# A change to a kernel

A Trainium2 kernel in Tile. Each change is traced through the code before it is run; then its result is given, and at the end why.

## The inputs

From the reference program:

~~~python
D_MODEL = 1024
BATCH = 1
SEQ = 1024
DEPTH = 1
HEAD_DIM = 64
FOX_HEADS = 8
FOX_WIDTH = FOX_HEADS * HEAD_DIM
DIFF_HEADS = 4
DIFF_QK_DIM = 64
DIFF_V_DIM = 2 * DIFF_QK_DIM
DIFF_WIDTH = DIFF_HEADS * DIFF_V_DIM
MIX_WIDTH = FOX_WIDTH + DIFF_WIDTH
D_FF = ((8 * D_MODEL + 767) // 768) * 256
BLOCK_Q = 128
EPS = 1e-6
NEG_INF = -1e30
SPLIT_SIZES = (
    FOX_WIDTH,
    FOX_WIDTH,
    FOX_WIDTH,
    FOX_HEADS,
    2 * DIFF_HEADS * DIFF_QK_DIM,
    2 * DIFF_HEADS * DIFF_QK_DIM,
    DIFF_WIDTH,
)
IN_WIDTH = sum(SPLIT_SIZES)
MIX_WIDTH_2 = D_MODEL
POOL_WIDTH = MIX_WIDTH_2 // 2
POOL_WINDOWS = (2, 4, 8, 16)
N_POOL_GROUPS = len(POOL_WINDOWS)
POOL_GROUP = POOL_WIDTH // N_POOL_GROUPS
NA_WIDTH = MIX_WIDTH_2 - POOL_WIDTH
NA_HEAD_DIM = 64
NA_HEADS = NA_WIDTH // NA_HEAD_DIM
GRID_W = 64
WIN_ROWS = 8
WIN_COLS = 16
COL_BLOCK = 16
COL_BAND = 2 * WIN_COLS
N_COL_BLOCKS = GRID_W // COL_BLOCK
D_FF_2 = 4 * D_MODEL
IN_WIDTH_2 = POOL_WIDTH + 3 * NA_WIDTH
def setup_inputs(seed=0):
    out = dict(first_inputs(seed))
    for name, value in second_inputs(seed + 1).items():
        if name != "x":
            out[name + "_2"] = value
    return out
def setup_inputs(seed=0):
    import zlib
    import numpy as np
    out = dict(_drawn_inputs(seed))
    spreads = {}
    factors = {'lambda_k1': 3.017,
     'lambda_q2': 3.182,
     'diff_norm_g': 4.685,
     'ffn_norm_g': 4.048,
     'norm_mix_g_2': 4.786,
     'norm_mlp_g_2': 3.349,
     'final_g_2': 2.875}
    for name, (base, spread) in spreads.items():
        noise = np.random.default_rng([zlib.crc32(name.encode()), seed]).standard_normal(out[name].shape)
        drawn = base * np.exp(spread * noise) if base else spread * noise
        out[name] = __import__('jax').numpy.asarray(drawn.astype(out[name].dtype))
    for name, factor in factors.items():
        out[name] = (out[name] * factor).astype(out[name].dtype)
    return out
~~~

## The kernel

This version passes the check below. Parts that the changes do not touch are left out, as marked.

~~~python
from contextlib import ExitStack
import numpy as np
import concourse.bass as bass
import concourse.tile as tile
from concourse import mybir
from concourse.masks import make_identity
from concourse._compat import with_exitstack
F32 = mybir.dt.float32
F32R = mybir.dt.float32r
AF = mybir.ActivationFunctionType
ALU = mybir.AluOpType
PSUM = bass.MemoryType.PSUM
DRAM = bass.MemoryType.DRAM
P = 128
NT = 8
NK = 8
S = 1024
EPS = 1e-6
NEG = -1e30
LAM_INIT = 0.2
BIG = 3.0e38
LAG = 2
# ... lines 23 to 27 left out
def f32(ap):
    return ap.bitcast(F32)
class Weights:
    def __init__(self, k, raw_pool, depth):
        self.k, self.raw_pool, self.depth = k, raw_pool, depth
        self.todo, self.loaded = [], []
        self.pool_low = False
    def add(self, aps):
        self.todo += aps
    def prefetch(self, depth=None):
        while self.todo and len(self.loaded) < (depth or self.depth):
            ap = self.todo.pop(0)
            n = ap.shape[-1]
            raw = self.raw_pool.tile([P, 2112], F32, tag="raw", name="raw")
            self.k.nc.sync.dma_start(raw[:, :n], ap)
            self.loaded.append((raw, n))
    def raw_piece(self):
        self.prefetch(1)
        raw, n = self.loaded.pop(0)
        self.prefetch()
        return raw[:, :n]
    def ring(self, *pools):
        self.slots = [p for p, n in pools for _ in range(n)]
    def get(self):
        self.prefetch(1)
        raw, n = self.loaded.pop(0)
        out, m = [], n // 2
        for k in range(2):
            pool = self.slots.pop(0)
            self.slots.append(pool)
            h = pool.tile([P, max(m, 1024)], F32R, tag="wh", name="wh")
            l = pool.tile([P, max(m, 1024)], F32R, tag="wl", name="wl")
            self.k.split(h[:, :m], l[:, :m], raw[:, k * m:(k + 1) * m], self.pool_low)
            out.append((h[:, :m], l[:, :m]))
        self.prefetch()
        return out
class Kern:
    def __init__(self, tc, ctx, a):
        self.tc, self.nc, self.a = tc, tc.nc, a
        nc = self.nc
        self.const = ctx.enter_context(tc.tile_pool(name="const", bufs=1))
        self.raw = ctx.enter_context(tc.tile_pool(name="rawp", bufs=2))
        self.sm = ctx.enter_context(tc.tile_pool(name="small", bufs=8))
        self.ps = ctx.enter_context(tc.tile_pool(name="ps", bufs=4, space=PSUM))
        self.dram = ctx.enter_context(tc.tile_pool(name="scr", bufs=1, space=DRAM))
        self.ident = self.const.tile([P, P], F32, name="ident")
        make_identity(nc, self.ident)
        self.mhalf = self.const.tile([P, 1], F32, name="mhalf")
        nc.vector.memset(self.mhalf, -0.5)
        self.w = Weights(self, self.raw, 2)
    def one(self):
        return self.ps.tile([P, 512], F32, tag="one", name="one", bufs=8)
    def stat(self, n=1):
        return self.sm.tile([P, n], F32, tag=f"st{n}", name="st")
    def split(self, h, l, src, pool=False):
        self.nc.scalar.activation(h, src, AF.Copy)
        (self.nc.gpsimd if pool else self.nc.vector).tensor_tensor(l, src, f32(h), ALU.subtract)
    def rstd(self, ss, width, pool=False):
        v = self.stat()
        (self.nc.gpsimd if pool else self.nc.vector).tensor_scalar(v, ss, 1.0 / width, EPS, ALU.mult, ALU.add)
        r = self.stat()
        self.nc.gpsimd.tensor_tensor(r, v, self.mhalf, ALU.pow)
        return r
    def rms(self, y, x, g, out=None, width=1024):
        ss = self.stat()
        self.nc.scalar.activation(y, x, AF.Square, accum_out=ss)
        r = self.rstd(ss, width)
        self.nc.vector.scalar_tensor_tensor(y if out is None else out, x, r, g, ALU.mult, ALU.mult)
    def gain(self, pool, i, name):
        g = pool.tile([P, 1024], F32, tag=name, name=name, bufs=1)
        self.nc.sync.dma_start(g, self.a["gains"][i:i + 1, :].partition_broadcast(P))
        return g
    def to_act(self, y, t):
        nc = self.nc
        actH, actL = self.act
        for b in range(2):
            ps = self.one()
            for j in range(4):
                k = 4 * b + j
                nc.tensor.transpose(ps[:, j * P:(j + 1) * P], y[:, k * P:(k + 1) * P], self.ident)
            v = ps.rearrange("p (k t) -> p k t", t=P)
            self.split(actH[:, 4 * b:4 * b + 4, t * P:(t + 1) * P],
                       actL[:, 4 * b:4 * b + 4, t * P:(t + 1) * P], v)
    def act_tiles(self, pool):
        aH = pool.tile([P, NK, S], F32R, name="actH")
        aL = pool.tile([P, NK, S], F32R, name="actL")
        self.act = (aH, aL)
        return aH, aL
    def proj_T(self, ps, w, cols, half, part=None):
        aH, aL = self.act
        n = 0
        for j in range(2):
            wH, wL = (y.rearrange("p (k c) -> p k c", k=4) for y in w[j])
            for w_, ac in ((wH, aH), (wH, aL), (wL, aH)):
                for k in range(4):
                    if part is None or n // 8 == part:
                        self.nc.tensor.matmul(ps, lhsT=w_[:, k, cols:cols + P],
                                              rhs=ac[:, 4 * j + k, half * 512:half * 512 + 512],
                                              start=(n == 0), stop=(n == 23))
                    n += 1
    def proj_tok(self, ps, w, t):
        aH, aL = self.act
        n = 0
        for j in range(2):
            wH, wL = (y.rearrange("p (k c) -> p k c", k=4) for y in w[j])
            for w_, ac in ((wH, aH), (wL, aH), (wH, aL)):
                for k in range(4):
                    self.nc.tensor.matmul(ps, lhsT=ac[:, 4 * j + k, t * P:(t + 1) * P], rhs=w_[:, k, :],
                                          start=(n == 0), stop=(n == 23))
                    n += 1
# ... lines 138 to 157 left out
        def one():
            nonlocal fd, nf
            g, c = fill.pop(0)
            g()
            fd += c
            nf += 1
# ... lines 164 to 199 left out
    def load_qk(self, pool, qd, kd, hd, bufs):
        nc = self.nc
        qh = pool.tile([P, S], F32R, tag="qh", name="qh", bufs=bufs)
        ql = pool.tile([P, S], F32R, tag="ql", name="ql", bufs=bufs)
        khl = pool.tile([P, S], F32R, tag="khl", name="khl", bufs=bufs)
        e = slice(hd * 64, (hd + 1) * 64)
        for j in range(2):
            h = slice(j * 64, (j + 1) * 64)
            nc.sync.dma_start(f32(khl)[h], kd[j, e])
            nc.sync.dma_start(f32(qh)[h], qd[0, e])
            nc.sync.dma_start(f32(ql)[h], qd[1, e])
        return qh, ql, khl
    def load_v(self, pool, vd, c0, n):
        nc = self.nc
        out = []
        kts = 1024 // n
        for j in range(NT // kts):
            v = pool.tile([P, 1024], F32R, tag="v", name="v", bufs=4)
            v = v.rearrange("p (t c) -> p t c", c=n)
            nc.sync.dma_start(f32(v), vd[:, j * kts:(j + 1) * kts, c0:c0 + n])
            out += [v[:, k, :] for k in range(kts)]
        return out
    def transposes(self, pool, pair, g):
        nc = self.nc
        out = []
        for m in range(g + 1):
# ... lines 226 to 233 left out
            ph = pool.tile([P, 512], F32R, tag="pth", name="pth", bufs=4)
            pl = pool.tile([P, 512], F32R, tag="ptl", name="ptl", bufs=4)
# ... lines 236 to 238 left out
    def head_out(self, pool, dst, ps, odd, n, view=None):
        nc = self.nc
        lo, hi = (64, 0) if odd else (0, 64)
        tmp = pool.tile([P, n], F32, tag="htmp", name="htmp", bufs=1)
        nc.scalar.activation(tmp[lo:lo + 64, :], ps[hi:hi + 64, :n], AF.Copy)
        a, b = ps[lo:lo + 64, :n], tmp[lo:lo + 64, :]
        if view:
            a, b = view(a), view(b)
        nc.vector.tensor_tensor(dst, a, b, ALU.add)
    def evac_qk(self, pool, ps, scale):
        nc = self.nc
        h = pool.tile([P, 512], F32R, tag="sh", name="sh")
        l = pool.tile([P, 512], F32R, tag="sl", name="sl")
        nc.scalar.activation(h, ps, AF.Copy, scale=scale)
        nc.vector.scalar_tensor_tensor(l, ps, scale, f32(h), ALU.mult, ALU.subtract)
        return h, l
    def norm_load(self, pool, gi):
        nc = self.nc
        xt, ys = [None] * NT, [None] * NT
        def load(t):
            xt[t] = pool.tile([P, S], F32, tag="e", name="xt", bufs=6)
            nc.sync.dma_start(xt[t], self.a["x"][t * P:(t + 1) * P, :])
        load(0)
        g = pool.tile([P, S], F32, tag="bias", name="gmix")
        nc.sync.dma_start(g, self.a["gains"][gi:gi + 1, :].partition_broadcast(P))
        load(1)
        load(2)
        self.w.prefetch(1)
        def norm(t):
            if t + 3 < NT:
                load(t + 3)
            ys[t] = pool.tile([P, S], F32, tag="b", name="y")
            self.rms(ys[t], xt[t], g)
        return norm, lambda t: self.to_act(ys[t], t)
    def block1_mix(self, enter_x):
        nc, tc, a = self.nc, self.tc, self.a
        mxd = [self.dram.tile([P, S], F32, name=f"mx{i}") for i in range(8)]
        vd = [self.dram.tile([P, NT, 512], F32, name=f"vd{i}") for i in range(4)]
        qd = [self.dram.tile([2, P, S], F32, name=f"q{i}") for i in range(8)]
        kd = [self.dram.tile([2, P, S], F32, name=f"k{i}") for i in range(8)]
        cd = self.dram.tile([8, S], F32, name="cd")
# ... lines 280 to 283 left out
        at_ctx = tc.tile_pool(name="att", bufs=2)
        at = at_ctx.__enter__()
        cT = at.tile([P, NT, 8], F32, name="cT", bufs=1)
        lam = at.tile([P, 1], F32, name="lam", bufs=1)
        tri = at.tile([P, P], F32, name="tri", bufs=1)
        gd = at.tile([P, P], F32, name="gd", bufs=1)
        at2_ctx = tc.tile_pool(name="att2", bufs=2)
        with tc.tile_pool(name="act", bufs=1, side="right") as apool, \
                tc.tile_pool(name="w1", bufs=2, side="right") as wp, \
                tc.tile_pool(name="stage", bufs=2, side="right") as st:
            self.act_tiles(apool)
            with tc.tile_pool(name="w1b", bufs=2, side="right") as wpb:
                self.w.ring((wp, 2), (wpb, 2))
                self.w.depth, self.w.pool_low = 1, True
                norm, trans = self.norm_load(at, 0)
                self.w.pool_low = False
                for t in range(NT):
                    norm(t)
                    if t == 1:
                        w = self.w.get()
                self.w.depth, self.w.pool_low = 2, True
                lf = at.tile([P, NT, 8], F32, name="lf", bufs=1)
                for t in range(NT + LAG):
                    if t < NT:
                        trans(t)
                    if t == 5:
                        w1 = self.w.get()
                        self.w.pool_low = False
                    if t >= LAG:
                        self.proj_v(st, w, vd, 0, t - LAG, lf)
                nc.sync.dma_start(tri, a["tri"])
                nc.sync.dma_start(gd, a["gd"][0:1, :].partition_broadcast(P))
                nc.vector.tensor_scalar(gd, gd, 1.0 - LAM_INIT, None, ALU.mult)
                self.lambda_(at, lam)
                for t in range(NT):
                    self.proj_v(st, w1, vd, 1, t, lf)
                    if t == 1:
                        finish = self.forget(at, lf, cT, cd)
                    if t == 3:
                        w = self.w.get()
# ... lines 324 to 330 left out
            at2 = at2_ctx.__enter__()
            self.w.ring((wp, 2))
            fill, done = [], {("f", 0): 0, ("f", 1): 0}
            for kind, i in self.FILL:
# ... lines 335 to 341 left out
            fox = lambda i: self.fox_pair(at, at2, i, qd[i], kd[i], vd, cd, cT, tri, mxd[i], done["f", i])
            diff = lambda h: self.diff_head(at, at2, h, qd[4 + h], kd[4 + h], vd, gd, lam, mxd[4 + h], done["d", h])
            units = fox(0) + fox(1) + diff(0) + fox(2) + diff(1) + fox(3) + diff(2) + diff(3)
            steps = self.pipeline(units)
# ... lines 346 to 354 left out
    FILL = (("v", 2), ("d", 0), ("f", 2), ("d", 1), ("f", 3), ("v", 3), ("d", 2), ("d", 3))
    def proj_v(self, st, w, vd, pc, t, lf=None):
# ... lines 357 to 360 left out
        vt = st.tile([P, 512], F32R, tag="sh", name="vt")
# ... lines 362 to 370 left out
        if pc == 0:
            nc.vector.tensor_copy(lf[:, t, :], ps[:, 256:264])
    def proj_v_all(self, st, vd, pc):
        w = []
        def f(t):
            if t == 0:
                w.append(self.w.get())
            self.proj_v(st, w[0], vd, pc, t)
        return [(lambda t=t: f(t), 2.6) for t in range(NT)]
    def proj_qk(self, st, qd, kd, i, w=None):
        nc = self.nc
        state = {"w": w}
        def f(qi, half, part):
            if state["w"] is None:
                state["w"] = self.w.get()
            if part == 0:
                state["ps"] = self.one()
            ps = state["ps"]
            self.proj_T(ps, state["w"], qi * P, half, part)
            if part == 2:
                hl = self.evac_qk(st, ps, 0.125 if qi == 0 else 1.0)
                for x in range(2):
                    nc.sync.dma_start((qd, kd)[qi][i][x, :, half * 512:(half + 1) * 512], f32(hl[x]))
        return [(lambda q=q, h=h, p=p: f(q, h, p), 1.73) for q in range(2) for h in range(2) for p in range(3)]
    def lambda_(self, vp, lam):
        nc, a = self.nc, self.a
        lv_ = vp.tile([P, 256], F32, tag="htmp", name="lv", bufs=1)
        lv = lv_.rearrange("p (a b) -> p a b", a=4)
        nc.sync.dma_start(lv_, a["lams"][0:1, :].partition_broadcast(P))
        prod = vp.tile([P, 64], F32, tag="dt1", name="lprod", bufs=1)
# ... lines 401 to 410 left out
    def forget(self, at, lfT, cT, cd):
        nc, a = self.nc, self.a
        mk = lambda nm: at.tile([8, S], F32, tag="e", name=nm, bufs=6)
        lf = mk("lf")
# ... lines 415 to 419 left out
        b = at.tile([8, 1], F32, tag="bf", name="bf", bufs=1)
# ... lines 421 to 438 left out
        def finish():
            ps = self.one()
            for t in range(NT):
                nc.tensor.transpose(ps[:, t * 8:t * 8 + 8], u[:, t * P:(t + 1) * P], self.ident[:8, :8])
            nc.vector.tensor_copy(cT.rearrange("p t h -> p (t h)"), ps[:, :64])
        return finish
    GROUPS = (2, 0, 3, 1)
    @staticmethod
    def pipeline(units, lags=(2, 3, 4)):
        out = []
        n = len(units)
        get = lambda k, j: units[k][j] if 0 <= k < n and len(units[k]) > j else []
        for k in range(-2, n + 5):
            out += get(k + 2, 4)
            s1, s2, s3, s4 = get(k, 0), *(get(k - d, j + 1) for j, d in enumerate(lags))
            h = (len(s1) + 1) // 2
            out += s1[:h] + s2 + s3[:1] + s1[h:] + s4 + s3[1:]
        return out
    def fox_pair(self, at, at2, i, qd, kd, vd, cd, cT, tri, mxd, need):
# ... lines 458 to 460 left out
        def load(hd):
            h = 2 * i + hd
            nc_row = at.tile([P, S], F32, tag="bias", name="negc")
            nc.sync.dma_start(nc_row, cd[h:h + 1, :].partition_broadcast(P))
            st[hd] = self.load_qk(at2, qd, kd, hd, 3) + (self.load_v(at2, vd[i // 2], (h % 4) * P, P), nc_row)
        def scores(u, hd, g, q):
            if u["first"] and hd == 0 and q == 0:
                st["mix"] = at2.tile([P, S], F32, tag="mix", name="mix", bufs=1)
# ... lines 469 to 473 left out
            b = at.tile([P, S], F32, tag="b", name="b")
# ... lines 475 to 477 left out
            e = at.tile([P, S], F32, tag="e", name="e", bufs=6)
# ... lines 479 to 499 left out
                def trans(u=u, g=g):
                    u["pts"] = self.transposes(at2, u["e"], g)
# ... lines 502 to 507 left out
    def diff_head(self, at, at2, h, qd, kd, vd, gd, lam, mxd, need):
# ... lines 509 to 511 left out
        def load():
            st["al"] = at.tile([P, S], F32, tag="bias", name="alibi")
            nc.sync.dma_start(st["al"], self.a["alibi"][:, h, :])
            st["qk"] = [self.load_qk(at2, qd, kd, c, 3) for c in range(2)]
            st["v"] = self.load_v(at2, vd[2 + h // 2], (h % 2) * 256, 256)
        def scores(u, g, q, c):
            if u["first"] and q == 0 and c == 0:
                st["mix"] = at2.tile([P, S], F32, tag="mix", name="mix", bufs=1)
# ... lines 520 to 524 left out
            if c == 0:
                e = at.tile([P, S], F32, tag="e", name="e", bufs=6)
            else:
                e = at.tile([P, S], F32, tag="b", name="e1")
# ... lines 529 to 532 left out
            else:
                e0 = u["e"][q][:, :nk]
                nc.gpsimd.tensor_scalar(e[:, :nk], e[:, :nk], r, lam, ALU.mult, ALU.mult)
                nc.gpsimd.tensor_scalar(e0, e0, u["r"], 1.0, ALU.mult, ALU.mult)
                nc.gpsimd.tensor_tensor(e0, e0, e[:, :nk], ALU.subtract)
        def values(u, g, q):
# ... lines 539 to 547 left out
            t1 = at.tile([P, P], F32, tag="dt1", name="dt1", bufs=1)
            t2 = at.tile([P, P], F32, tag="dt2", name="dt2", bufs=4)
# ... lines 550 to 556 left out
        def turn(u, g):
            tp = self.one()
            for q in range(2):
                nc.tensor.transpose(tp[:, q * P:(q + 1) * P], u["o"][q], self.ident)
            nc.scalar.activation(st["mix"][:, 2 * g * P:(2 * g + 2) * P], tp[:, :256], AF.Copy)
            if g == self.GROUPS[-1]:
                nc.sync.dma_start(mxd, st["mix"])
        for g in self.GROUPS:
            u = {"e": [], "o": [], "first": g == self.GROUPS[0]}
            def trans(u=u, g=g):
                u["pts"] = self.transposes(at2, u["e"], g)
# ... lines 568 to 572 left out
                          [(load, 0.0, need)] if u["first"] else []))
        return units
    def mix_raw(self, mxd, c):
        m = self.raw.tile([P, 2112], F32, tag="raw", name="mixin")
        m = m[:, :2048].rearrange("p (k t) -> p k t", k=2)
        for kk in range(2):
            self.nc.sync.dma_start(m[:, kk, :], mxd[2 * c + kk])
        return m
    def mix_load(self, mxd, c, m=None):
        if m is None:
            m = self.mix_raw(mxd, c)
        mh, ml = self.ahal()
        for kk in range(2):
            self.split(mh[:, kk, :], ml[:, kk, :], m[:, kk, :])
        return mh, ml
    def mix_ops(self, mxd, c):
        return self.mix_load(mxd, c) + (self.w.get(),)
    def w_out(self, x, mxd, cs):
        ops = {}
        def f(c, t):
            if t == 0:
                ops[c] = self.mix_ops(mxd, c)
            self.down(x, [ops[c]], t)
        return [(lambda c=c, t=t: f(c, t), 2.6) for c in cs for t in range(NT)]
    def w_out_early(self, x, mxd, cs, ops, mix0):
        def f(c, t):
            if c == cs[0] and t == 0:
                ops[c] = self.mix_load(mxd, c, m=mix0) + (self.w.get(),)
            elif t == 0:
                ops[c] += (self.w.get(),)
            if c == cs[0]:
                self.nc.sync.dma_start(x[t], self.a["x"][t * P:(t + 1) * P, :])
            if t == 4 and c + 1 not in ops and c != cs[-1]:
                ops[c + 1] = self.mix_load(mxd, c + 1)
            self.down(x, [ops[c]], t)
        return [(lambda c=c, t=t: f(c, t), 2.6) for c in cs for t in range(NT)]
    def ahal(self):
        return (self.ap.tile([P, 2, S], F32R, tag="ah", name="ah"),
                self.ap.tile([P, 2, S], F32R, tag="al", name="al"))
    AHEAD = 4
    def opened(self, es, name, bufs, side="left"):
        return es.enter_context(self.tc.tile_pool(name=name, bufs=bufs, side=side, reuse_waits="tile"))
    def sub(self, out, a, b, pool=True):
        (self.nc.gpsimd if pool else self.nc.vector).tensor_tensor(out, a, b, ALU.subtract)
    def add(self, out, a, b, pool=True):
        (self.nc.gpsimd if pool else self.nc.vector).tensor_tensor(out, a, b, ALU.add)
    def prod(self, ps, pairs, first, last=True):
        n, total = 0, 3 * len(pairs)
        for which in range(3):
            for ah, al, bh, bl in pairs:
                l, r = ((ah, bh), (ah, bl), (al, bh))[which]
                self.nc.tensor.matmul(ps, lhsT=l, rhs=r, start=(first and n == 0), stop=(n == total - 1),
                                      skip_group_check=True)
                n += 1
    def norm_tile(self, pool, x, t, gs, bufs):
        y = pool.tile([P, S], F32, tag="y", name="y", bufs=bufs)
        for g in gs[:-1]:
            self.rms(y, x[t], g, out=x[t])
        self.rms(y, x[t], gs[-1])
        return y
    def last_tile(self, pool, x, right, left, g, final):
        nc = self.nc
        y = pool.tile([P, S], F32, tag="y", name="y", bufs=4)
        v = None
        for c, f in ((512, right), (0, left)):
            f()
            xs = x[:, c:c + 512]
# ... lines 640 to 647 left out
        r = self.stat()
        nc.gpsimd.tensor_tensor(r, v, self.mhalf, ALU.pow)
        nc.scalar.activation(y[:, 512:], x[:, 512:], AF.Copy, scale=r)
        nc.vector.scalar_tensor_tensor(y[:, :512], x[:, :512], r, g[:, :512], ALU.mult, ALU.mult)
        for c, eng in ((0, nc.sync), (512, nc.scalar)):
            eng.dma_start(final[:, c:c + 512], y[:, c:c + 512])
    def turn_split(self, src, name, j):
        ps = self.one()
        for k in range(4):
            self.nc.tensor.transpose(ps[:, k * P:(k + 1) * P], src[:, k * P:(k + 1) * P], self.ident)
        h, l = self.acts[name]
        self.split(h[:, :, j * P:(j + 1) * P], l[:, :, j * P:(j + 1) * P], ps.rearrange("p (k t) -> p k t", t=P))
    def load_raw(self, src):
        t = self.raw.tile([P, 2112], F32, tag="raw", name="raw")[:, :src.shape[-1]]
        self.nc.sync.dma_start(t, src)
        return t
    def w_split(self, u, name, src, pool=False):
        h = self.wr.tile([P, 512], F32R, tag="wh", name="wh", bufs=8)
        l = self.wr.tile([P, 512], F32R, tag="wl", name="wl", bufs=8)
        self.split(h, l, src, pool)
        u[name] = (h, l)
    def w_sums(self, u, raw, pool):
        q = [raw[:, k * 512:(k + 1) * 512] for k in range(4)]
        s3 = pool.tile([P, 512], F32, tag="tq", name="s3", bufs=2)
        self.sub(s3, q[0], q[2])
        self.add(q[2], q[2], q[3])
        self.sub(q[0], q[2], q[0])
        self.sub(q[1], q[1], q[0])
        u["src"] = {"s2": q[0], "s1": q[2], "s3": s3, "a22": q[3], "s4": q[1]}
    def w_rest(self, u, *names):
        for n in names:
            self.w_split(u, n, u["src"][n])
    def wide(self, ps, u, w, act, first):
        (wh, wl), (bh, bl) = u[w], self.acts[act]
        self.prod(ps, [(wh[:, k * P:(k + 1) * P], wl[:, k * P:(k + 1) * P], bh[:, k, :], bl[:, k, :])
                       for k in range(4)], first)
    def wide_users(self, misc, md, n, gated, late):
        nc = self.nc
        where = [(c, p) for c, np_ in enumerate(self.chunks(n)) for p in range(np_)]
        def users(k):
            f = {}
            c, p = where[k]
            def new(q):
                f[q] = misc.tile([P, 512], F32, tag="y", name="f", bufs=6)
                return f[q]
            def store(q):
                late.append(lambda t=f[q]: nc.sync.dma_start(md[c][:, (0, 2, 1, 3)[q], p, :], t))
            def combine(dst, ps, other, neg):
                if neg:
                    nc.vector.tensor_tensor(dst, other, ps, ALU.subtract)
                else:
                    nc.vector.tensor_tensor(dst, ps, other, ALU.add)
            def gate(q, ps, other, neg=False):
                d = new(q)
                if other is not None:
                    combine(d, ps, other, neg)
                    ps = d
                nc.scalar.activation(d, ps, AF.Silu)
            def up(q, ps, other, neg=False):
                if other is None:
                    nc.vector.tensor_tensor(f[q], ps, f[q], ALU.mult)
                else:
                    t = misc.tile([P, 512], F32, tag="tq", name="cu", bufs=2)
                    combine(t, ps, other, neg)
                    nc.vector.tensor_tensor(f[q], t, f[q], ALU.mult)
                store(q)
            def relu(q, ps, other, neg=False):
                d = new(q)
                if other is not None:
                    combine(d, ps, other, neg)
                    ps = d
                nc.scalar.activation(d, ps, AF.Relu)
                nc.scalar.activation(d, d, AF.Square)
                store(q)
# ... lines 722 to 724 left out
    def chunks(n):
        return [min(4, n - k) for k in range(0, n, 4)]
    def ffn(self, x, xd, mxd, wo, close_w, gi, n, gated, wts, wd, md, finish):
        nc, tc = self.nc, self.tc
        E = mybir.EngineType
        L = self.AHEAD
        mixin = self.mix_raw(mxd, 3)
        wraw = self.load_raw(wo)
        close_w()
# ... lines 734 to 736 left out
        slot = lambda: op.tile([P, 4, 512], F32R, tag="o", name="o")
        two = lambda tag: (aB.tile([P, 4, 512], F32R, tag=tag + "h", name=tag + "h"),
                           aB.tile([P, 4, 512], F32R, tag=tag + "l", name=tag + "l"))
# ... lines 740 to 753 left out
        def stores(keep):
            while len(late) > keep:
                late.pop(0)()
        users = self.wide_users(misc, md, n, gated, late)
        G = len(users)
# ... lines 759 to 761 left out
        man.enter_context(tc.manual_schedule(engines={E.Activation, E.DVE, E.Pool, E.SP}))
        def p1(i):
            u = us[i]
            b = u["b"] = self.one()
            self.wide(b, u, "a11", "b11", True)
            u["p1"] = p1p.tile([P, 512], F32, tag="p1", name="p1")
            nc.scalar.activation(u["p1"], b, AF.Copy)
        def p2(i):
            u = us[i]
            self.wide(u["b"], u, "a12", "b21", False)
            u["use"](0, u["b"], None)
        raws = [first(0), first(1)]
        r = [None] * NT
        def scaled(t):
            nc.vector.scalar_tensor_tensor(x[t], x[t], r[t], g, ALU.mult, ALU.mult)
# ... lines 777 to 801 left out
        def sums(j):
            lo, hi = x[j], x[j + 4]
            t2 = misc.tile([P, 512], F32, tag="y", name="t2s", bufs=6)
            self.sub(lo[:, :512], hi[:, :512], lo[:, :512], False)
            self.sub(t2, hi[:, 512:], lo[:, :512], False)
            self.sub(hi[:, :512], hi[:, 512:], hi[:, :512])
            self.sub(lo[:, 512:], t2, lo[:, 512:])
            ts[j] = (("b22", hi[:, 512:]), ("t1", lo[:, :512]), ("t2", t2), ("t3", hi[:, :512]), ("t4", lo[:, 512:]))
        def turn(j):
            for nm, src in ts[j]:
                self.turn_split(src, nm, j)
# ... lines 813 to 832 left out
        raws.append(self.load_raw(wts[1]))
        wc = 4 * 512
        hid = lambda c, q: md[c][:, q].rearrange("p a b -> p (a b)")
        wsrc = lambda c, q, w: wd[c][:, q * w:(q + 1) * w]
        o2, o1, B = [], [], [None] * 4
        def operand(o, raw, part):
            if part == 0:
                o += [flat(slot()), flat(slot())]
            sl = slice(part * 1024, part * 1024 + 1024)
            self.split(o[-2][:, sl], o[-1][:, sl], raw[:, sl])
        for i in range(G):
            u = us[i]
# ... lines 845 to 850 left out
            mk = lambda nm: misc.tile([P, 512], F32, tag=nm, name=nm)
# ... lines 852 to 865 left out
            if not nxt:
                operand(o1, raws.pop(0), 1)
                B[0], B[1] = raws.pop(0), self.load_raw(wsrc(0, 1, wc))
            if nxt:
                stores(0)
# ... lines 871 to 893 left out
            if ahead:
                p2(i + L)
            if i == G - 4:
                t = self.raw.tile([P, 2112], F32, tag="raw", name="raw")[:, :wc]
                raws += [t, self.load_raw(wts[i + 2])]
                nc.sync.dma_start(t, wsrc(0, 2, wc))
            elif i + 2 < G:
                raws.append(self.load_raw(wts[i + 2]))
            if i == G - 3:
                raws.append(self.load_raw(hid(0, 0)))
            elif i == G - 2:
                raws.append(self.load_raw(wsrc(0, 0, wc)))
            if nxt:
                stores(1 if ahead else 0)
# ... lines 908 to 915 left out
        mt = lambda: mq.tile([P, 2048], F32, tag="mq", name="mq")
        A = [None] * 4
# ... lines 918 to 929 left out
        r_u = ExitStack()
        u23 = self.opened(r_u, "u23", 1, "right")
        U = u23.tile([P, 4, 512], F32, tag="u3", name="u3")
        for what, q in ((B, 3), (A, 1), (B, 2)):
            what[q] = self.load_to(wq, "wq", wsrc(0, q, wc) if what is B else hid(0, q))
        r2 = ExitStack()
        r2.callback(r_op.close)
# ... lines 937 to 940 left out
    def load_to(self, pool, tag, src):
        t = pool.tile([P, 2048], F32, tag=tag, name=tag)[:, :src.shape[-1]]
        self.nc.sync.dma_start(t, src)
        return t
    def ffn_deep(self, x, U, hid, wsrc, n, slot, mq, wq, ready, finish):
# ... lines 946 to 948 left out
        X = lambda q, j: x[(q // 2) * 4 + j][:, (q % 2) * 512:(q % 2) * 512 + 512]
# ... lines 950 to 956 left out
        def load(c, what, q):
            if c > end:
                return
            ch = chunks[c]
            w = ch["w"]
            if what == "A":
                ch["A"][q] = self.load_to(*((wq, "wq") if q == 1 else (mq, "mq")), hid(c, q))
            elif q < 2:
                ch["B"][q] = self.load_raw(wsrc(c, q, w))
            else:
                ch["B"][q] = self.load_to(wq, "wq", wsrc(c, q, w))
        def temps(c):
            ch = chunks[c]
            ch["sa"] = mq.tile([P, 2048], F32, tag="mq", name="sa")[:, :ch["w"]]
            ch["tb"] = wq.tile([P, 2048], F32, tag="wq", name="tb")[:, :ch["w"]]
        def halves(w):
            h = (w // 512 + 1) // 2 * 512
            return ((0, h), (h, w))
        def sums(c, k):
            ch = chunks[c]
            if k in ch["o"]:
                return
            A, B, w = ch["A"], ch["B"], ch["w"]
            if k == 5:
                temps(c)
            sa, tb = ch.get("sa"), ch.get("tb")
            fa, fb = {5: ((self.add, sa, A[2], A[3]), (self.sub, tb, B[1], B[0])),
                      6: ((self.sub, sa, sa, A[0]), (self.sub, tb, B[3], tb)),
                      3: ((self.sub, sa, A[1], sa), None),
                      7: ((self.sub, A[2], A[0], A[2]), (self.sub, B[1], B[3], B[1])),
                      4: (None, (self.sub, tb, tb, B[2]))}.get(k, (None, None))
            for f, pool in ((fa, True), (fb, False)):
                if f:
                    for lo, hi in halves(w):
                        f[0](f[1][:, lo:hi], f[2][:, lo:hi], f[3][:, lo:hi], pool)
            if k == 5:
                load(c + 1, "B", 0)
        def splits(c, k):
# ... lines 995 to 1001 left out
            o = {}
            def half(nm, src):
                h, l = o[nm] = [slot().rearrange("p a b -> p (a b)") for _ in range(2)]
                for lo, hi in halves(w):
                    self.split(h[:, lo:hi], l[:, lo:hi], src[:, lo:hi])
# ... lines 1007 to 1020 left out
        def mm(ps, o, j, start, np_):
            ah, al, bh, bl = o
            n, total = 0, 3 * np_
            for p in range(np_):
                sl, sb = slice(p * 512 + j * P, p * 512 + (j + 1) * P), slice(p * 512, p * 512 + 512)
                for l, r in ((ah, bh), (ah, bl), (al, bh)):
                    nc.tensor.matmul(ps, lhsT=l[:, sl], rhs=r[:, sb], start=(start and n == 0), stop=(n == total - 1),
                                     skip_group_check=True)
                    n += 1
        def acc(dst, ps, op=ALU.add):
            nc.vector.tensor_tensor(dst, dst, ps, op)
# ... lines 1032 to 1075 left out
    def na_v(self, pool, w, pc, t):
        nc = self.nc
        ps = self.one()
        self.proj_tok(ps[:, :256], w, t)
        vt = pool.tile([P, 512], F32R, tag="sh", name="vt", bufs=2)
        v4 = vt.rearrange("p (u s e) -> p u s e", u=2, s=4)
        s4 = ps[:, :256].rearrange("p (u s e) -> p u s e", u=2, s=2)
        self.split(v4[:, :, 0:4:3, :], v4[:, :, 1:3, :], s4)
        for r in range(2):
            nc.sync.dma_start(self.vnd[t // 2, :, (t % 2) * 2 + r, pc * 512:(pc + 1) * 512],
                              f32(vt)[r * 64:(r + 1) * 64])
    def block2_mix(self, x, mxd, w_out_start):
        nc, tc, a = self.nc, self.tc, self.a
        vnd = self.vnd
        qd = [self.dram.tile([2, P, S], F32, name=f"nq{i}") for i in range(4)]
        kd = [self.dram.tile([2, P, S], F32, name=f"nk{i}") for i in range(4)]
        with tc.tile_pool(name="na", bufs=2, side="right", reuse_waits="tile") as at, \
                tc.tile_pool(name="st2", bufs=2, side="right", reuse_waits="tile") as st:
# ... lines 1094 to 1112 left out
    def na_proj(self, at, st, qd, kd, i):
        nc = self.nc
        state = {"w": None}
        def f(qi, half, part):
# ... lines 1117 to 1124 left out
            h = st.tile([P, 512], F32R, tag="sh", name="sh")
            l = st.tile([P, 512], F32R, tag="sl", name="sl")
            f = at.tile([P, 512], F32, tag="ws", name="sf", bufs=1)
# ... lines 1128 to 1136 left out
            for x, sx in ((0, h), (1, l)):
                d, src = (qd, kd)[qi][i][x], f32(sx)
                if qi == 0:
                    d = d.rearrange("e (j f c) -> e j f c", j=4, f=2)[:, :, half, :]
                    src = src.rearrange("e (j c) -> e j c", j=4)
                else:
                    d = d[:, half * 512:(half + 1) * 512]
                nc.sync.dma_start(d, src)
        return [(lambda q=q, h=h, p=p: f(q, h, p), 1.73) for q in range(2) for h in range(2) for p in range(3)]
    def na_pair(self, at, i, qd, kd, vnd, mxd):
# ... lines 1147 to 1149 left out
        def load(hd):
            if hd == 0:
                st["mix"] = at.tile([P, S], F32, tag="mix", name="mix", bufs=2)
            st[hd] = self.load_qk(at, qd, kd, hd, 2)
        def scores(u, hd, j):
# ... lines 1155 to 1160 left out
            bias = at.tile([P, 2, 384], F32, tag="nbias", name="nbias")
            nc.sync.dma_start(bias.rearrange("p a b -> p (a b)"), self.a["nab"][h, j])
            u["v"] = at.tile([P, 4, P], F32R, tag="nv", name="nv", bufs=3)
            nc.sync.dma_start(f32(u["v"]), vnd[:, b0:b0 + 32, :, h * P:(h + 1) * P].rearrange("g c r e -> (c r) g e"))
            e = u["e"] = at.tile([P, 2, 384], F32, tag="ne", name="ne", bufs=3)
# ... lines 1166 to 1173 left out
        def trans(u):
            u["pts"] = []
            for blocks in (((0, 1), (1, 0), (0, 2), (1, 1)), ((0, 0), (1, 2))):
                tp = self.one()
                n = len(blocks) * P
                for m, (hf, kb) in enumerate(blocks):
                    nc.tensor.transpose(tp[:, m * P:(m + 1) * P], u["e"][:, hf, kb * P:(kb + 1) * P], self.ident)
                ph = at.tile([P, n], F32R, tag=f"nph{n}", name="nph", bufs=n // 256)
                pl = at.tile([P, n], F32R, tag=f"npl{n}", name="npl", bufs=n // 256)
                self.split(ph, pl, tp[:, :n])
                u["pts"].append((ph, pl))
        def values(u, hd, j):
            o = self.one()
            plan = [(1, 0, 0, 256, 0), (2, 0, 256, 256, 0), (0, 1, 0, 128, 0), (3, 1, 128, 128, 128)]
            for m, (g, s, off, n, col) in enumerate(plan):
                for x in range(2):
                    nc.tensor.matmul(o[:, col:col + n], lhsT=u["v"][:, g, :], rhs=u["pts"][s][x][:, off:off + n],
                                     start=(m == 0 and x == 0), stop=(m == 3 and x == 1))
            mix = st["mix"]
            dst = mix[hd * 64:(hd + 1) * 64].rearrange("p (r jj c) -> p r jj c", jj=4, c=16)[:, :, j, :]
            self.head_out(at, dst, o, hd == 1, 256, view=lambda t: t.rearrange("p (r c) -> p r c", c=16))
            if hd == 1 and j == 3:
                nc.sync.dma_start(mxd, mix)
# ... lines 1197 to 1203 left out
    def pool_mix(self, at, st, mxd):
        nc, a = self.nc, self.a
        wf = at.tile([P, 512], F32, tag="ws", name="wpf", bufs=1)
        nc.sync.dma_start(wf, a["wpool"])
        wh = at.tile([P, 512], F32R, name="wph", bufs=1)
        wl = at.tile([P, 512], F32R, name="wpl", bufs=1)
        self.split(wh, wl, wf)
        psc = at.tile([P, 4], F32, name="psc", bufs=1)
        nc.sync.dma_start(psc, a["pscale"])
        rc = at.tile([P, 64], F32, name="rc", bufs=1)
        nc.sync.dma_start(rc, a["rcount"].partition_broadcast(P))
        state = {}
        def proj(g, half, part):
            if g % 2 == 0 and half == 0 and part == 0:
                state["w"] = self.w.get()
            if half == 0 and part == 2:
                u = state["u"] = at.tile([P, 1040], F32, tag="u", name="u", bufs=1)
# ... lines 1221 to 1230 left out
        def sums(g, n):
            u, gs, size = state[g]["u"], state[g], 2 << g
            if n == 0:
                gs["s"], gs["m"] = at.tile([P, 1040], F32, tag="ws", name="ws", bufs=1), 1039
                nc.vector.tensor_tensor(gs["s"][:, :1039], u[:, 0:1039], u[:, 1:1040], ALU.add)
                return
            s = gs["s"]
            if n <= g:
                step = 1 << n
                m = gs["m"] = gs["m"] - step
                nc.vector.tensor_tensor(s[:, :m], s[:, 0:m], s[:, step:m + step], ALU.add)
                return
            off = 8 - size // 2
            edge = at.tile([P, 16], F32, tag="edge", name="edge")
            for k, t0 in ((0, 0), (1, S - 8)):
                ek, r_ = edge[:, k * 8:k * 8 + 8], rc[:, g * 16 + k * 8:g * 16 + k * 8 + 8]
                nc.vector.tensor_tensor(ek, s[:, off + t0:off + t0 + 8], r_, ALU.mult)
                nc.vector.tensor_tensor(ek, ek, u[:, 8 + t0:16 + t0], ALU.subtract)
            um = u[:, 8:8 + S]
            nc.vector.scalar_tensor_tensor(um, s[:, off:off + S], 1.0 / size, um, ALU.mult, ALU.subtract)
            nc.vector.tensor_copy(um[:, :8], edge[:, :8])
            nc.vector.tensor_copy(um[:, S - 8:], edge[:, 8:])
            gs["hl"] = []
            for half in range(2):
                mh = st.tile([P, 512], F32R, tag="sh", name="pmh")
                ml = st.tile([P, 512], F32R, tag="sl", name="pml")
                self.split(mh, ml, um[:, half * 512:half * 512 + 512])
                gs["hl"].append((mh, ml))
        def mixg(g):
            mix = at.tile([P, S], F32, tag="mix", name="mix", bufs=2)
            for half in range(2):
                sl = slice(half * 512, half * 512 + 512)
                mh, ml = state[g]["hl"][half]
                ps = self.one()
                for n, (w_, m2) in enumerate(((wh, mh), (wh, ml), (wl, mh))):
                    nc.tensor.matmul(ps, lhsT=w_[:, g * P:(g + 1) * P], rhs=m2, start=(n == 0), stop=(n == 2))
                nc.scalar.activation(mix[:, sl], ps, AF.Copy, scale=psc[:, g:g + 1])
            nc.sync.dma_start(mxd[g], mix)
        out = []
# ... lines 1270 to 1277 left out
    def run(self, out):
        nc, tc, a = self.nc, self.tc, self.a
        ex = ExitStack()
        ex.enter_context(tc.manual_schedule(engines={mybir.EngineType.PE}))
        opened = self.opened
        rx, rw = ExitStack(), ExitStack()
        def enter_x():
            xp = opened(rx, "xres", 1, "right")
            wH = opened(rw, "wH", 3, "right")
            self.ap = opened(rw, "ahal", 2, "right")
            self.w.ring((wH, 3))
            self.w.pool_low = True
            self.ops = {}
            return [xp.tile([P, S], F32, name=f"x{t}") for t in range(NT)]
        x, mxd = self.block1_mix(enter_x)
        xd = [self.dram.tile([P, S], F32, name=f"xd{t}") for t in range(NT)]
        hidden = lambda nm, n: [self.dram.tile([P, 4, np_, 512], F32, name=f"{nm}{c}")
                                for c, np_ in enumerate(self.chunks(n))]
        self.vnd = self.dram.tile([4, 64, 4, 1024], F32, name="vn")
# ... lines 1297 to 1299 left out
        def finish1(stage, x, steps, l2, r2, u23):
# ... lines 1301 to 1308 left out
            npool = opened(nf, "nf", 1)
            gs = [self.gain(npool, i, n) for i, n in ((2, "gfin"), (3, "gmix2"))]
            ys, rs = [None] * NT, [None] * NT
            wh, wl = (u23.tile([P, 4, 512], F32R, tag=nm, name="w" + nm).rearrange("p a b -> p (a b)")
                      for nm in ("u2", "u3"))
            w0 = [(wh[:, k * 1024:(k + 1) * 1024], wl[:, k * 1024:(k + 1) * 1024]) for k in range(2)]
            def square(t):
                ss = self.stat()
                nc.scalar.activation(ys[t], x[t], AF.Square, accum_out=ss)
                rs[t] = self.rstd(ss, S, True)
            def norms(n):
                if n < NT:
                    ys[n] = npool.tile([P, S], F32, tag="y", name="y", bufs=4)
                    square(n)
                if 0 <= n - 1 < NT:
                    t = n - 1
                    nc.vector.scalar_tensor_tensor(x[t], x[t], rs[t], gs[0], ALU.mult, ALU.mult)
                    square(t)
                if 0 <= n - 2 < NT:
                    t = n - 2
                    nc.vector.scalar_tensor_tensor(ys[t], x[t], rs[t], gs[1], ALU.mult, ALU.mult)
# ... lines 1330 to 1375 left out
        mxd2 = [self.dram.tile([P, S], F32, name=f"my{i}") for i in range(8)]
        left = ExitStack()
        def w_out_start():
            st["actp"].close()
            self.ap = opened(left, "ahal2", 2)
            wX2 = opened(left, "wX2", 1)
            self.w.slots.append(wX2)
            self.w.add([a["wo2"][i] for i in range(3)])
            return self.mix_load(mxd2, 0) + (self.w.get(),)
# ... lines 1385 to 1387 left out
        def close_w():
            left.close()
            r3.close()
        def finish2(stage, x, steps, l2, r2, u23):
# ... lines 1392 to 1395 left out
            with tc.tile_pool(name="nf2", bufs=1, reuse_waits="tile") as npool:
                g = self.gain(npool, 5, "gfinal")
                ys, rs = [None] * NT, [None] * NT
                def norms(n):
                    if n < NT - 1:
                        ys[n] = npool.tile([P, S], F32, tag="y", name="y", bufs=4)
                        ss = self.stat()
                        nc.scalar.activation(ys[n], x[n], AF.Square, accum_out=ss)
                        rs[n] = self.rstd(ss, S, True)
                    if n:
                        t = n - 1
                        nc.vector.scalar_tensor_tensor(ys[t], x[t], rs[t], g, ALU.mult, ALU.mult)
                        nc.sync.dma_start(out[t * P:(t + 1) * P, :], ys[t])
# ... lines 1409 to 1429 left out
@with_exitstack
def body(ctx: ExitStack, tc: tile.TileContext, out, a):
    Kern(tc, ctx, a).run(out)
def _pieces(w, cols):
    w = w[:, cols]
    return w.reshape(8, P, w.shape[1]).transpose(1, 0, 2).reshape(P, -1)
def _down(w):
    n = w.shape[0] // 256
    return w.reshape(n, 2, P, w.shape[1]).transpose(0, 2, 1, 3).reshape(n, P, -1)
def _quads(w):
    return w.reshape(2, 4, P, 2, P).transpose(2, 3, 0, 1, 4).reshape(P, -1)
def _deep(w):
    w = w.reshape(-1, 2, P, 2, 512)
    return [w[c:c + 4].transpose(2, 1, 3, 0, 4).reshape(P, -1) for c in range(0, w.shape[0], 4)]
def _nab(rpb):
    rows, cols = np.arange(16), np.arange(64)
# ... lines 1446 to 1462 left out
def _layouts(i):
    A = {k: np.asarray(v) for k, v in i.items()}
# ... lines 1465 to 1504 left out
def kernel(**inputs):
# ... lines 1506 to 1510 left out
    for name, a in _layouts(inputs).items():
        arrays[f"in_{name}_dram"] = a
        args[name] = nc.dram_tensor(f"in_{name}_dram", a.shape, mybir.dt.from_np(a.dtype), kind="ExternalInput").ap()
    out = nc.dram_tensor("out_0_dram", (S, 1024), F32, kind="ExternalOutput").ap()
# ... lines 1515 to 1519 left out
~~~

## The check

Each version is built for the chip and then run in the instruction-level simulator with its race detector on. The run must end, and the outputs must be finite and agree with the reference within bounds. A version can fail by a data race, a semaphore race, a deadlock, NaN or inf, wrong values, a read of memory that it has not written, or a refusal by the build. The simulator fills memory that was never written with NaN and refuses most reads of bytes that still belong to an earlier tile. Tile gives a tile its slot at its first write; tiles of one tag take their slots in the order in which the code first writes them, while other ready work may be reordered; a deadlock over slots is found when the kernel is built.

## Change 1, to the kernel above

~~~diff
--- before.py
+++ after.py
@@ -38,7 +38,7 @@
         while self.todo and len(self.loaded) < (depth or self.depth):
             ap = self.todo.pop(0)
             n = ap.shape[-1]
-            raw = self.raw_pool.tile([P, 2112], F32, tag="raw", name="raw")
+            raw = (self.wider if n > 2048 else self.raw_pool).tile([P, max(n, 2048)], F32, tag="raw", name="raw")
             self.k.nc.sync.dma_start(raw[:, :n], ap)
             self.loaded.append((raw, n))
     def raw_piece(self):
@@ -55,8 +55,8 @@
         for k in range(2):
             pool = self.slots.pop(0)
             self.slots.append(pool)
-            h = pool.tile([P, max(m, 1024)], F32R, tag="wh", name="wh")
-            l = pool.tile([P, max(m, 1024)], F32R, tag="wl", name="wl")
+            h = pool.tile([P, max(-(-m // 64) * 64, 1024)], F32R, tag="wh", name="wh")
+            l = pool.tile([P, max(-(-m // 64) * 64, 1024)], F32R, tag="wl", name="wl")
             self.k.split(h[:, :m], l[:, :m], raw[:, k * m:(k + 1) * m], self.pool_low)
             out.append((h[:, :m], l[:, :m]))
         self.prefetch()
@@ -66,13 +66,17 @@
         self.tc, self.nc, self.a = tc, tc.nc, a
         nc = self.nc
         self.const = ctx.enter_context(tc.tile_pool(name="const", bufs=1))
+        self.const.tile([P, 32], F32, name="padl")
+        padr = ctx.enter_context(tc.tile_pool(name="padr", bufs=1, side="right"))
+        padr.tile([P, 56], F32, name="padr")
         self.raw = ctx.enter_context(tc.tile_pool(name="rawp", bufs=2))
         self.sm = ctx.enter_context(tc.tile_pool(name="small", bufs=8))
         self.ps = ctx.enter_context(tc.tile_pool(name="ps", bufs=4, space=PSUM))
         self.dram = ctx.enter_context(tc.tile_pool(name="scr", bufs=1, space=DRAM))
         self.ident = self.const.tile([P, P], F32, name="ident")
         make_identity(nc, self.ident)
-        self.mhalf = self.const.tile([P, 1], F32, name="mhalf")
+        self.cols = self.const.tile([P, 64], F32, name="cols")
+        self.mhalf, self.lam = self.cols[:, 0:1], self.cols[:, 1:2]
         nc.vector.memset(self.mhalf, -0.5)
         self.w = Weights(self, self.raw, 2)
     def one(self):
@@ -284,7 +288,7 @@
         at_ctx = tc.tile_pool(name="att", bufs=2)
         at = at_ctx.__enter__()
         cT = at.tile([P, NT, 8], F32, name="cT", bufs=1)
-        lam = at.tile([P, 1], F32, name="lam", bufs=1)
+        lam = self.lam
         tri = at.tile([P, P], F32, name="tri", bufs=1)
         gd = at.tile([P, P], F32, name="gd", bufs=1)
         at2_ctx = tc.tile_pool(name="att2", bufs=2)
@@ -292,8 +296,10 @@
                 tc.tile_pool(name="w1", bufs=2, side="right") as wp, \
                 tc.tile_pool(name="stage", bufs=2, side="right") as st:
             self.act_tiles(apool)
-            with tc.tile_pool(name="w1b", bufs=2, side="right") as wpb:
-                self.w.ring((wp, 2), (wpb, 2))
+            with tc.tile_pool(name="w1b", bufs=2, side="right") as wpb, \
+                    tc.tile_pool(name="w1c", bufs=2, side="right") as wpc:
+                self.w.wider = wpc
+                self.w.slots = [wpc, wpc, wp, wp, wpc, wpc, wpb, wpb]
                 self.w.depth, self.w.pool_low = 1, True
                 norm, trans = self.norm_load(at, 0)
                 self.w.pool_low = False
@@ -302,7 +308,7 @@
                     if t == 1:
                         w = self.w.get()
                 self.w.depth, self.w.pool_low = 2, True
-                lf = at.tile([P, NT, 8], F32, name="lf", bufs=1)
+                lf = at.tile([P, P], F32, tag="dt2", name="lf", bufs=4)[:, :64].rearrange("p (t h) -> p t h", h=8)
                 for t in range(NT + LAG):
                     if t < NT:
                         trans(t)
@@ -573,8 +579,8 @@
                           [(load, 0.0, need)] if u["first"] else []))
         return units
     def mix_raw(self, mxd, c):
-        m = self.raw.tile([P, 2112], F32, tag="raw", name="mixin")
-        m = m[:, :2048].rearrange("p (k t) -> p k t", k=2)
+        m = self.raw.tile([P, 2048], F32, tag="raw", name="mixin")
+        m = m.rearrange("p (k t) -> p k t", k=2)
         for kk in range(2):
             self.nc.sync.dma_start(m[:, kk, :], mxd[2 * c + kk])
         return m
@@ -658,7 +664,7 @@
         h, l = self.acts[name]
         self.split(h[:, :, j * P:(j + 1) * P], l[:, :, j * P:(j + 1) * P], ps.rearrange("p (k t) -> p k t", t=P))
     def load_raw(self, src):
-        t = self.raw.tile([P, 2112], F32, tag="raw", name="raw")[:, :src.shape[-1]]
+        t = self.raw.tile([P, 2048], F32, tag="raw", name="raw")[:, :src.shape[-1]]
         self.nc.sync.dma_start(t, src)
         return t
     def w_split(self, u, name, src, pool=False):
@@ -894,7 +900,7 @@
             if ahead:
                 p2(i + L)
             if i == G - 4:
-                t = self.raw.tile([P, 2112], F32, tag="raw", name="raw")[:, :wc]
+                t = self.raw.tile([P, 2048], F32, tag="raw", name="raw")[:, :wc]
                 raws += [t, self.load_raw(wts[i + 2])]
                 nc.sync.dma_start(t, wsrc(0, 2, wc))
             elif i + 2 < G:
@@ -1208,7 +1214,7 @@
         wh = at.tile([P, 512], F32R, name="wph", bufs=1)
         wl = at.tile([P, 512], F32R, name="wpl", bufs=1)
         self.split(wh, wl, wf)
-        psc = at.tile([P, 4], F32, name="psc", bufs=1)
+        psc = at.tile([P, 64], F32, name="psc", bufs=1)[:, :4]
         nc.sync.dma_start(psc, a["pscale"])
         rc = at.tile([P, 64], F32, name="rc", bufs=1)
         nc.sync.dma_start(rc, a["rcount"].partition_broadcast(P))
@@ -1231,7 +1237,7 @@
         def sums(g, n):
             u, gs, size = state[g]["u"], state[g], 2 << g
             if n == 0:
-                gs["s"], gs["m"] = at.tile([P, 1040], F32, tag="ws", name="ws", bufs=1), 1039
+                gs["s"], gs["m"] = at.tile([P, 1088], F32, tag="ws", name="ws", bufs=1), 1039
                 nc.vector.tensor_tensor(gs["s"][:, :1039], u[:, 0:1039], u[:, 1:1040], ALU.add)
                 return
             s = gs["s"]
@@ -1241,7 +1247,7 @@
                 nc.vector.tensor_tensor(s[:, :m], s[:, 0:m], s[:, step:m + step], ALU.add)
                 return
             off = 8 - size // 2
-            edge = at.tile([P, 16], F32, tag="edge", name="edge")
+            edge = at.tile([P, 24], F32, tag="edge", name="edge")[:, :16]
             for k, t0 in ((0, 0), (1, S - 8)):
                 ek, r_ = edge[:, k * 8:k * 8 + 8], rc[:, g * 16 + k * 8:g * 16 + k * 8 + 8]
                 nc.vector.tensor_tensor(ek, s[:, off + t0:off + t0 + 8], r_, ALU.mult)
~~~

### Trace

1. The hunks, in order.
 - `prefetch`: the raw tile comes from `self.wider` when n > 2048, otherwise from `raw_pool`; its width is `max(n, 2048)`.
 - `get`: the `wh`/`wl` width is rounded up to a multiple of 64.
 - `__init__`: unwritten `padl` (128 B) in `const`, a right-side pool `padr` (224 B), and one `cols` tile holding `mhalf` in column 0 and `lam` in column 1.
 - `block1_mix`: `lam` comes from `cols`; a new pool `w1c` has bufs=2; the slot list has eight entries; `lf` becomes a view of a `dt2` tile.
 - `mix_raw`, `load_raw` and the G-4 tile: 2112 becomes 2048.
 - `pool_mix`: `psc`, `ws` and `edge` get wider tiles.

2. Is `self.wider` set before it is used? The printed prefetch calls start in `norm_load`, at `self.w.prefetch(1)`. It is called after `self.w.wider = wpc`. Lines 280 to 283 are left out and cannot be judged. On the printed order the attribute exists.

3. Which pieces are wider than 2048? `proj_v` for pc 0 reads `ps[:, 256:264]`, so that piece has 264 columns × 8 = 2112. Others: 256 × 8 = 2048 for projections; `_down` gives 2 × 1024 = 2048. One wide piece, popped by the first `get`, inside the `with` that holds `w1c`. No later printed piece reaches the closed pool.

4. The slot list by hand, starting `[wpc, wpc, wp, wp, wpc, wpc, wpb, wpb]`.
 - Get 1: m = 1056, -(-1056//64)*64 = 1088, both halves in `wpc`, filling its two `wh` and two `wl` slots. `h[:, :m]` is written and returned, so columns 1056 to 1087 are never read; 1056/4 = 264 keeps the `k=4` view.
 - Get 2 (t == 5): m = 1024, two slots of `wp`.
 - Get 3 (t == 3 of the second loop): `wpc` again. Its slots are those of get 1, whose readers are the `proj_v(..., 0, ...)` matmuls, all written in the earlier loop. The writes wait for that release and none of those readers waits for get 3. No cycle.
 - Get 4, if lines 324 to 330 take it: `wpb`.

5. Does get 3 outlive `w1c`? Before, it lay in `wp`, which stays open; now it lies in a pool closing with `w1b`. `done` starts with `("f", 0)` and `("f", 1)` at 0, so those two projections precede the fill; `at2_ctx.__enter__()` follows at the outer indentation. Lines 324 to 330 hold the uses and are left out. In the old list a fourth get went to `wpb`, with the same lifetime. Nothing printed uses get 3 after the close. After `ring((wp, 2))` the next get takes `wp`, waiting for get 2's readers, which are earlier.

6. Raw slots: the wide tile takes one `wpc` slot. With depth 1 the second piece takes one of two `rawp` slots. After get 2 it pops that one and prefetches two: one in the free slot, the other after get 2's splits. The splits are already traced and need only operands present and the free `wh` and `wl` slots of `wp`, so there is no deadlock.

7. Space while `w1c` is open. `w1c` holds 2 × 8448 + 4 × 4352 = 34304 B. The known rest: `const` 896, `padr` 224, `rawp` 16384, `small` about 256, `att` about 45856, `act` 65536, `w1` 16384, `stage` 8192, `w1b` 16384. The sum is 204416 B, under 208 KiB = 212992 by about 8.4 KiB. As a cross-check, `att2` alone is 36864 + 16384 + 4096 + 16384 = 73728 B; it replaces `w1b` and `w1c` (50688 B) afterwards. That later peak is therefore higher by 23040 B, and the passing code has the same `att2`. There the change lowers the total: `rawp` and `w1` drop 512 B each, `lam` and `lf` leave `att`, against about 576 B added. The limit is met wherever it was met before.

8. `cols`: `memset(self.mhalf, -0.5)` writes column 0 before the first `pow` reads it. Column 1 is written by `lambda_(at, lam)` (body left out, but it received the same [P, 1] shape) before the diff units read `lam`. Nothing reads columns 2 to 63. Could a late write of column 1 disturb a GpSimd read of `mhalf`? The byte ranges differ, and a coarser dependency only adds a wait on earlier instructions. Both slices are fp32, start at multiples of 4 and keep partitions in dim 0, as the Trainium skill's SBUF page asks.

9. `lf`: the view `[:, :64]` splits into 8 × 8, so `lf[:, t, :]` is [P, 8], as the copy from `ps[:, 256:264]` needs. All eight t are written in the LAG loop; `forget` comes at t == 1 of the next loop. The tag has 4 slots; `t2` in `diff_head` comes much later, with the same [P, P] shape, and on account of `lf` can wait only for readers in `forget`. No NaN bytes lie in the 64 used columns.

10. Narrower raw tiles: `mix_raw` fills 2 × 1024, its whole width. `w_sums` reads 4 × 512 = 2048, `operand` reads 2 × 1024, and `wc` = 2048. `_quads` gives 2·2·4·128 = 2048 columns per row. No access passes the end.

11. `pool_mix`: `psc` is cut to 4 columns and filled by its DMA; `ws` reads stay below 1039; `edge` is cut to 16, both 8-wide halves written before the copies. Growth is about 500 B, with `rawp` 512 B smaller. These close.

12. The pads: `padl` and `padr` have no writer and no reader, so neither NaN nor a race can come from them. `padr` is entered first on the right and leaves last through `ctx`, so nesting holds. Whether the builder accepts a tile that is never written is not shown; the verdict does not rest on it.

13. Weighing: no printed line yields a certain fault. The riskiest new access is get 3 rewriting `wpc` slots that held get 1; it is closed by all `proj_v(st, w, vd, 0, ...)` calls ending in the loop before. What remains is builder handling of unwritten tiles and the hidden lines 324 to 330. The forecast is a pass.

Verdict before the run: it passes the check (chance of passing: 80 in 100).

### Result

The version passed the check.

## Why change 1 passed

A near version deadlocked:

~~~text
DeadlockException: Deadlock detected!
Tile wh_169 (needed by I-171, InstActivation from kernel.py::87) is waiting for a slot of tag 'wh' (without tag= or offset=, a tile's tag is its name) of pool 'w1c' (bufs=1); all of that tag's slots are held by wh_165.
Tile y_205 (needed by I-207, InstActivation from kernel.py::97) is waiting for a slot of tag 'b' of pool 'att' (bufs=2); all of that tag's slots are held by y_187, y_197.
Tile raw_1020 (needed by I-1021, InstDMACopy from kernel.py::42) is waiting for a slot of tag 'raw' (without tag= or offset=, a tile's tag is its name) of pool 'rawp' (bufs=2); all of that tag's slots are held by raw_412, raw_770.
[cut]
~~~

From that version to this one:

~~~diff
--- before.py
+++ after.py
@@ -298,5 +298,5 @@
             self.act_tiles(apool)
             with tc.tile_pool(name="w1b", bufs=2, side="right") as wpb, \
-                    tc.tile_pool(name="w1c", bufs=1, side="right") as wpc:
+                    tc.tile_pool(name="w1c", bufs=2, side="right") as wpc:
                 self.w.wider = wpc
                 self.w.slots = [wpc, wpc, wp, wp, wpc, wpc, wpb, wpb]
~~~

The change could most easily have broken at the first `get`. For k = 0 and k = 1 it pops `wpc` twice, so two `wh` and two `wl` tiles of 1088 columns go to one pool. Both halves must live together: each `proj_v` call takes the pair `w`, eight calls reuse it, and `wh` of the first half frees only after the last of them. Those calls also need the second half.

The line `tc.tile_pool(name="w1c", bufs=2, side="right")` gives each tag two slots, so both halves fit. Get 3 returns to `wpc` only after all `proj_v(st, w, vd, 0, ...)` calls are written.

The near version differs only in `bufs=1`. Its message fits: `wh_169` waits for tag `wh` of `w1c`, "all of that tag's slots are held by wh_165". `wh_165` is likely the first half and `wh_169` the second. The `y` and `raw` waits likely follow: y tiles await transposes, and later raw tiles await splits.

The deciding rule, from the code and the message: a slot frees only after its tile's last reader, so tiles read together need that many slots.

On a chip. No chip run of this version is shown, and a pass in the simulator leaves that open.

The trace in hindsight. Step 4 decided it: get 1 was placed as "filling its two `wh` and two `wl` slots", and get 3 after get 1's readers. Step 13 ranked get 3 as the riskiest; the near run shows get 1's two halves were the tighter place.

Step 7 is false in "under 208 KiB = 212992" as the room to meet: its own 204416 + 23040 gives 227456 B with `att2` open, above that figure, yet the build passed. Its `att` sum also rests on hidden `htmp` widths, but their removal does not bring the total below 212992. The Trainium skill's SBUF page gives about 208 KiB usable, so the build likely applied another limit. Step 7's "The limit is met wherever it was met before" and step 11's "These close" do not follow either: the 576 B of `padl`, `padr` and `cols` stay open for the whole kernel, so after block 1, where only the 512 B of `rawp` is saved, the total grows by about 64 B, and by about 560 B in `pool_mix`.

Steps 5, 8 and 13 leaned on left-out lines. The pass settles the unwritten pads and get 3's lifetime for the checker.

To carry over. When weight halves are moved into another pool, count per tag how many tiles a single consumer needs alive at once, and compare that with the tag's `bufs` (the tile's own `bufs=` where it is given, here the pool's). Then check that a later reuse of the slots comes after the last reader.
